# A change to a kernel

A Trainium2 kernel in Tile for eight cores. Each change is traced through the code before it is run; then its result is given, and at the end why.

## The inputs

From the reference program:

~~~python
D_MODEL = 1024
BATCH = 1
SEQ = 256
DEPTH = 2
CHUNK = 64
D_MIX = D_MODEL
N_SUB = 3
EPS = 1e-6
D_FF = ((8 * D_MODEL // 3 + 127) // 128) * 128
M_HEADS = 4
M_DQK = D_MODEL // 16
M_DV = D_MODEL // 8
M_WIDTH = M_HEADS * M_DV
GATE_CAP = 15.0
CONV_WIDTH = D_MODEL // 4
CONV_K = 3
A_HEADS = 4
A_KV_HEADS = 2
A_GROUP = A_HEADS // A_KV_HEADS
A_DH = D_MODEL // 16
A_WIDTH = A_HEADS * A_DH
WINDOW = 128
WIN_CHUNKS = WINDOW // CHUNK
N_BUCKETS = 32
MAX_DISTANCE = 128
SPLIT_SIZES = (M_HEADS * M_DQK, M_HEADS * M_DQK, M_WIDTH, M_HEADS, M_HEADS, M_WIDTH,
               CONV_WIDTH, CONV_WIDTH, CONV_WIDTH,
               A_HEADS * A_DH, A_KV_HEADS * A_DH, A_KV_HEADS * A_DH)
P_IN = sum(SPLIT_SIZES)
kernel_name = 'hybrid_mlstm_conv_swa_block'
_drawn_inputs = setup_float32
def setup_float32(seed: int = 0) -> dict:
    key = jax.random.key(0)
    ks = jax.random.split(key, 18)
    f32 = jnp.float32
    D = D_MODEL
    def nrm(k, shape, scale):
        return jax.random.normal(k, shape, f32) * scale
    return {
        'x': nrm(ks[0], (BATCH, SEQ, D), 1.0),
        'c': nrm(ks[1], (BATCH, D), 1.0),
        'ada_w': nrm(ks[2], (DEPTH, D, N_SUB * 3 * D), 0.5 * D ** -0.5),
        'ada_b': nrm(ks[3], (DEPTH, N_SUB * 3 * D), 0.01),
        'norm_pre': 1.0 + nrm(ks[4], (DEPTH, N_SUB, D), 0.05),
        'norm_post': 1.0 + nrm(ks[5], (DEPTH, N_SUB, D), 0.05),
        'ffn_w_gate': nrm(ks[6], (DEPTH, 2, D, D_FF), D ** -0.5),
        'ffn_w_up': nrm(ks[7], (DEPTH, 2, D, D_FF), D ** -0.5),
        'ffn_w_down': nrm(ks[8], (DEPTH, 2, D_FF, D), D_FF ** -0.5),
        'w_in': nrm(ks[9], (DEPTH, D, P_IN), D ** -0.5),
        'mlstm_igate_bias': nrm(ks[10], (DEPTH, M_HEADS), 0.1),
        'mlstm_fgate_bias': jnp.linspace(3.0, 6.0, M_HEADS, dtype=f32)[None, :]
                            + nrm(ks[11], (DEPTH, M_HEADS), 0.1),
        'mlstm_head_norm': 1.0 + nrm(ks[12], (DEPTH, M_WIDTH), 0.05),
        'conv_w': nrm(ks[13], (DEPTH, CONV_K, CONV_WIDTH), CONV_K ** -0.5),
        'attn_sinks': nrm(ks[14], (DEPTH, A_HEADS), 0.5),
        'rel_bias_table': nrm(ks[15], (N_BUCKETS, A_HEADS), 0.5),
        'w_out': nrm(ks[16], (DEPTH, D_MIX, D), D_MIX ** -0.5),
    }
def setup_float32(seed=0):
    import zlib
    import numpy as np
    out = dict(_drawn_inputs(seed))
    spreads = {}
    factors = {'mlstm_igate_bias': 64.0, 'attn_sinks': 8.0}
    for name, (base, spread) in spreads.items():
        noise = np.random.default_rng([zlib.crc32(name.encode()), seed]).standard_normal(out[name].shape)
        drawn = base * np.exp(spread * noise) if base else spread * noise
        out[name] = jnp.asarray(drawn.astype(out[name].dtype))
    for name, factor in factors.items():
        out[name] = (out[name] * factor).astype(out[name].dtype)
    return out
def setup_inputs():
    return {k: jnp.asarray(v).astype(jnp.bfloat16) for k, v in setup_float32(0).items()}
~~~

## The kernel

This version passes the check below. Lines that stand in the diff are not repeated here, as marked.

~~~python
import ml_dtypes
import numpy as np
import concourse.bass as bass
from concourse import mybir
BF = mybir.dt.bfloat16
F32 = mybir.dt.float32
I32 = mybir.dt.int32
A = mybir.AluOpType
AF = mybir.ActivationFunctionType
AX = mybir.AxisListType
RG = [list(range(8))]
EPS = 1e-6
NB = 2
T = 128
DFF = 2816
FS = DFF // 8
FBLK = [(0, 128), (128, 128), (256, 96)]
MAGIC = float(0x5F3759DF)
def input_shard_spec():
    c = ("core_a", "core_b", "hbm")
    return {
# ... lines 22 to 27 stand in the diff
    large = 8 + (np.log(np.maximum(n, 1) / 8) / np.log(128 / 8) * 8).astype(np.int32)
    large = np.minimum(large, 15)
    return (rel > 0).astype(np.int32) * 16 + np.where(n < 8, n, large)
def _consts():
    ident = np.eye(128, dtype=np.float32)
    s = np.arange(128)
    tri = np.where(s[:, None] > s[None, :], 1e30, 0.0).astype(np.float32)
    i = np.arange(128)[:, None]
    j = np.arange(256)[None, :]
    kc, qc = j // 64 - 2, i // 64
    amask = np.where((kc == qc) | (kc == qc - 1), 0.0, -1e30).astype(np.float32)
    rel = np.arange(384) - 255
    oh = (np.arange(32)[:, None] == _bucket(rel)[None, :]).astype(np.float32)
    return ident, tri, amask, oh
def kernel(tc, ins, outs):
    nc = tc.nc
    V, S, PE, SP, G = nc.vector, nc.scalar, nc.tensor, nc.sync, nc.gpsimd
    out = outs[0]
    pid = nc.partition_id()
    own = bass.ds(pid * 128, 128)
    from contextlib import ExitStack
    with ExitStack() as es:
        cst = es.enter_context(tc.sbuf_pool(name="cst", bufs=1))
        wk = es.enter_context(tc.sbuf_pool(name="wk", bufs=2))
        psp = es.enter_context(tc.psum_pool(name="psp", bufs=1))
        drp = nc.dram_tensor("bias_scratch", [2, 128, 384], BF)
        def bank(tag, bufs, dt=F32):
            return psp.tile([128, 512 if dt == F32 else 1024], dt, name="ps_" + tag, tag=tag, bufs=bufs)
        def pa():
            return bank("A", 3)
        def pb():
            return bank("B", 2)
        def py_():
            return bank("Y", 2)
        c_id, c_tri, c_am, c_oh = _consts()
        identf = cst.tile([128, 128], F32, name="identf")
        trim = cst.tile([128, 128], F32, name="trim")
        am = cst.tile([128, 256], F32, name="am")
# ... lines 66 to 95 stand in the diff
            wu.append(cst.tile([128, 8, FS], BF, name=f"wu{s}"))
# ... lines 97 to 115 stand in the diff
        sk = cst.tile([128, 2, 2], F32, name="sk")
        tb_ = cst.tile([32, 2], BF, name="tb_")
        h4 = pid % 4
        g2 = pid % 2
        for l in range(2):
            S.dma_start(out=gb_b[:, l, 0:1], in_=ins["mlstm_igate_bias"][l:l + 1, bass.ds(h4, 1)].to_broadcast([128, 1]))
# ... lines 122 to 137 stand in the diff
                    ld(128, 128, pid * 128 + (1800 - 512))
                    ld(256, 128, pid * 128 + (2056 - 512))
                with c2.Else():
                    ld(0, 128, pid * 128 + (2312 - 768))
# ... lines 142 to 222 stand in the diff
                inc = cc.remote_dma_broadcast_einops(dst, src, remote_sem=r, repeat="R p f -> S p R f")
                cc.wait_inc(r, inc, acquire=[dst])
        def alltoall(dst, src):
            with tc.collective(replica_groups=RG, shared_outs=[dst], sems=1) as cc:
# ... lines 227 to 311 stand in the diff
        Gc = [cst.tile([128, 256], F32, name=f"Gc{l}") for l in range(2)]
        Mx = [cst.tile([128, 256], F32, name=f"Mx{l}") for l in range(2)]
        acol = [cst.tile([128, 2], F32, name=f"acol{l}") for l in range(2)]
        uc = [cst.tile([128, 258], F32, name=f"uc{l}") for l in range(2)]
        akT = [cst.tile([128, 256], BF, name=f"akT{l}") for l in range(2)]
# ... lines 317 to 325 stand in the diff
            for h in range(2):
                p = pa()
                PE.matmul(p[:, 0:384], lhsT=tb_[:, h:h + 1].to_broadcast([32, 128]), rhs=ohb[:], start=True, stop=True)
                rb = wk.tile([128, 384], BF, name="rb")
                V.tensor_copy(rb[:], p[:, 0:384])
                S.dma_start(out=drp[h], in_=rb[:])
                bb = wk.tile([128, 256], BF, name="bb")
                src = bass.AP(drp, h * 128 * 384 + 127, [[383, 128], [1, 256]])
                S.dma_start(out=bb[:], in_=src)
                V.tensor_tensor(bias[:, h], bb[:], am[:], op=A.add)
        def make_wrep(l):
# ... lines 337 to 372 stand in the diff
            V.scalar_tensor_tensor(jk[:], ab[:], 1.0, identf[:], op0=A.mult, op1=A.mult, accum_out=acol[l][:, b:b + 1])
# ... lines 374 to 394 stand in the diff
                PE.matmul(pc[:, 0:128], lhsT=kT[l][:, j * 128:j * 128 + 128], rhs=qT[:], start=True, stop=True)
                V.scalar_tensor_tensor(P[:, j], pc[:, 0:128], 0.125, D[:, j], op0=A.mult, op1=A.mult)
            pn = pa()
            pd = pa()
            for j in range(b + 1):
                PE.matmul(pn[:, 0:128], lhsT=vv[l][:, j], rhs=P[:, j], start=j == 0, stop=j == b)
            for j in range(b + 1):
                PE.matmul(pd[:, 0:128], lhsT=ones[:], rhs=P[:, j], start=j == 0, stop=j == b)
            sn = wk.tile([128, 128], BF, name="sn")
            S.activation(sn[:], pn[:, 0:128], AF.Square)
            pm = pa()
            PE.matmul(pm[:, 0:128], lhsT=o128[:], rhs=sn[:], start=True, stop=True)
            da = wk.tile([128, 128], F32, name="da")
            S.activation(da[:], pd[:, 0:128], AF.Abs)
            V.tensor_tensor(da[:], da[:], fl[:], op=A.max)
            V.scalar_tensor_tensor(da[:], da[:], EPS, da[:], op0=A.mult, op1=A.mult)
# ... lines 411 to 453 stand in the diff
            first = True
            for h in range(2):
                pc = pa()
                PE.matmul(pc[:, 0:nk], lhsT=qz[:, h], rhs=akT[l][:, 0:nk], start=True, stop=True)
                ss = wk.tile([128, 256], F32, name="ss")
                V.scalar_tensor_tensor(ss[:, 0:nk], pc[:, 0:nk], 0.125, bias[:, h, j0:256], op0=A.mult, op1=A.add)
                m = wk.tile([128, 4], F32, name="m")
                V.tensor_reduce(m[:, 0:1], ss[:, 0:nk], axis=AX.X, op=A.max)
                V.tensor_scalar(m[:, 1:2], m[:, 0:1], sk[:, l, h:h + 1], -1.0, op0=A.max, op1=A.mult)
                rr = wk.tile([128, 4], F32, name="rr")
                S.activation(ss[:, 0:nk], ss[:, 0:nk], AF.Exp, bias=m[:, 1:2], accum_out=rr[:, 0:1])
                S.activation(rr[:, 1:2], sk[:, l, h:h + 1], AF.Exp, bias=m[:, 1:2])
                V.tensor_tensor(rr[:, 2:3], rr[:, 0:1], rr[:, 1:2], op=A.add)
                V.reciprocal(rr[:, 3:4], rr[:, 2:3])
                pp = wk.tile([128, 256], BF, name="pp")
                V.tensor_scalar(pp[:, 0:nk], ss[:, 0:nk], rr[:, 3:4], None, op0=A.mult)
                pt = bank("T", 1, BF)
                for j in range(b + 1):
                    PE.transpose(pt[:, j * 128:j * 128 + 128], pp[:, j * 128:j * 128 + 128], ident[:])
                pT = wk.tile([128, 256], BF, name="pT")
                V.tensor_copy(pT[:, 0:nk], pt[:, 0:nk])
                for j in range(b + 1):
                    c0 = 64 if h == 0 else 0
                    PE.matmul(po[:, 0:128], lhsT=vz[l][:, j, c0:c0 + 128], rhs=pT[:, j * 128:j * 128 + 128], start=first, stop=h == 1 and j == b)
                    first = False
# ... lines 479 to 552 stand in the diff
~~~

## The check

Each version is built for the chip and then run in the instruction-level simulator with its race detector on. The run must end, and the outputs must be finite and agree with the reference within bounds. A version can fail by a data race, a semaphore race, a deadlock, NaN or inf, wrong values, a read of memory that it has not written, or a refusal by the build. The simulator fills memory that was never written with NaN and refuses most reads of bytes that still belong to an earlier tile. Tile gives a tile its slot at its first write; tiles of one tag take their slots in the order in which the code first writes them, while other ready work may be reordered; a deadlock over slots is found when the kernel is built.

## Change 1, to the kernel above

~~~diff
--- before.py
+++ after.py
@@ -22,6 +22,7 @@
         "ffn_w_gate": (None, None, None, c),
         "ffn_w_up": (None, None, None, c),
         "ffn_w_down": (None, None, c, None),
+        "w_out": (None, c, None),
     }
 def _bucket(rel):
     n = np.abs(rel)
@@ -66,30 +67,42 @@
         ohb = cst.tile([32, 384], BF, name="ohb")
         ident = cst.tile([128, 128], BF, name="ident")
         ones = cst.tile([128, 128], BF, name="ones")
-        sixt = cst.tile([128, 128], BF, name="sixt")
+        o1024 = cst.tile([128, 128], BF, name="o1024")
         o128 = cst.tile([128, 128], BF, name="o128")
-        scol = cst.tile([128, 4], BF, name="scol")
         onesf = cst.tile([128, 128], F32, name="onesf")
         zerof = cst.tile([128, 128], F32, name="zerof")
-        cT = cst.tile([128, 8], BF, name="cT")
+        kc = cst.tile([128, 2], F32, name="kc")
+        V.memset(kc[:, 0:1], EPS)
+        V.memset(kc[:, 1:2], 15.0)
+        chain = []
+        def load(out, in_):
+            d = SP.dma_start(out=out, in_=in_)
+            chain.append(d)
+            if len(chain) > 14:
+                tc.add_manual_dep(
+                    d.ins, chain[-3].ins.name,
+                    mybir.DependencyInfo(mybir.DependencyClass.Sync, mybir.DependencyReason.DATA),
+                    reason="pace",
+                )
         c8 = cst.tile([8, 128], BF, name="c8")
         S.dma_start(out=c8[:], in_=ins["c"].rearrange("a (k p) -> (a k) p", p=128))
-        S.dma_start(out=identf[:], in_=nc.inline_tensor(c_id, name="k_ident")[:, :])
-        vr = cst.tile([38, 128], BF, name="vr")
-        S.dma_start(out=vr[0:18], in_=ins["ada_b"].rearrange("l (j f) -> (l j) f", f=1024)[:, own])
-        S.dma_start(out=vr[18:24], in_=ins["norm_pre"].rearrange("l s f -> (l s) f")[:, own])
-        S.dma_start(out=vr[24:30], in_=ins["norm_post"].rearrange("l s f -> (l s) f")[:, own])
-        S.dma_start(out=vr[30:32], in_=ins["mlstm_head_norm"][:, bass.ds((pid % 4) * 128, 128)])
-        S.dma_start(out=vr[32:38], in_=ins["conv_w"].rearrange("l k f -> (l k) f")[:, bass.ds((pid % 2) * 128, 128)])
-        adw = [cst.tile([128, 8, 9, 128], BF, name=f"adw{l}") for l in range(2)]
-        def load_ada(l, j):
-            SP.dma_start(out=adw[l][:, :, j], in_=ins["ada_w"][l].rearrange("(k p) (j f) -> p k j f", p=128, f=1024)[:, :, j, own])
-        for j in range(3):
-            load_ada(0, j)
-        xo = cst.tile([128, 2, 128], BF, name="xo")
-        SP.dma_start(out=xo[:], in_=ins["x"][0].rearrange("(b p) f -> p b f", p=128)[:, :, own])
-        xfull = cst.tile([128, 2, 1024], BF, name="xfull")
-        SP.dma_start(out=xfull[:], in_=ins["x"][0].rearrange("(b p) f -> p b f", p=128))
+        S.dma_start(out=ident[:], in_=nc.inline_tensor(c_id.astype(ml_dtypes.bfloat16), name="k_ident")[:, :])
+        xs = cst.tile([32, 1024], BF, name="xs")
+        for b in range(NB):
+            S.dma_start(out=xs[b * 16:b * 16 + 16], in_=ins["x"][0, bass.ds(pid * 16 + b * 128, 16)])
+        vr0 = cst.tile([96, 128], BF, name="vr0")
+        vr1 = cst.tile([80, 128], BF, name="vr1")
+        vr2 = cst.tile([72, 128], BF, name="vr2")
+        S.dma_start(out=vr0[0:48], in_=ins["norm_pre"].rearrange("l s (k p) -> (l s k) p", p=128))
+        S.dma_start(out=vr0[48:96], in_=ins["norm_post"].rearrange("l s (k p) -> (l s k) p", p=128))
+        S.dma_start(out=vr1[0:72], in_=ins["ada_b"][0].rearrange("(k p) -> k p", p=128))
+        adw = [cst.tile([128, 3, 8, 384], BF, name=f"adw{l}") for l in range(2)]
+        def load_ada(l, i):
+            src = ins["ada_w"][l].rearrange("(k p) f -> p k f", p=128)
+            for hk in range(2):
+                k = slice(hk * 4, hk * 4 + 4)
+                load(adw[l][:, i, k], src[:, k, bass.ds(pid * 384 + i * 3072, 384)])
+        load_ada(0, 0)
         wg, wu, wd = [], [], []
         for s in range(4):
             wg.append(cst.tile([128, 8, FS], BF, name=f"wg{s}"))
@@ -97,19 +110,20 @@
             wd.append(cst.tile([128, 3, 1024], BF, name=f"wd{s}"))
         def load_ffn(s):
             l, i = divmod(s, 2)
-            SP.dma_start(out=wg[s][:], in_=ins["ffn_w_gate"][l, i].rearrange("(k p) f -> p k f", p=128))
-            SP.dma_start(out=wu[s][:], in_=ins["ffn_w_up"][l, i].rearrange("(k p) f -> p k f", p=128))
-            SP.dma_start(out=wd[s][:, 0:2], in_=ins["ffn_w_down"][l, i, 0:256].rearrange("(k p) f -> p k f", p=128))
-            SP.dma_start(out=wd[s][0:96, 2], in_=ins["ffn_w_down"][l, i, 256:352])
+            for w, n in ((wg, "ffn_w_gate"), (wu, "ffn_w_up")):
+                for hk in range(2):
+                    k = slice(hk * 4, hk * 4 + 4)
+                    load(w[s][:, k], ins[n][l, i].rearrange("(k p) f -> p k f", p=128)[:, k])
+            load(wd[s][:, 0:2], ins["ffn_w_down"][l, i, 0:256].rearrange("(k p) f -> p k f", p=128))
+            load(wd[s][0:96, 2], ins["ffn_w_down"][l, i, 256:352])
         load_ffn(0)
+        S.dma_start(out=vr1[72:74], in_=ins["mlstm_head_norm"][:, bass.ds((pid % 4) * 128, 128)])
+        S.dma_start(out=vr1[74:80], in_=ins["conv_w"].rearrange("l k f -> (l k) f")[:, bass.ds((pid % 2) * 128, 128)])
+        S.dma_start(out=vr2[:], in_=ins["ada_b"][1].rearrange("(k p) -> k p", p=128))
+        S.dma_start(out=identf[:], in_=nc.inline_tensor(c_id, name="k_identf")[:, :])
         S.dma_start(out=trim[:], in_=nc.inline_tensor(c_tri, name="k_tri")[:, :])
         S.dma_start(out=am[:], in_=nc.inline_tensor(c_am, name="k_am")[:, :])
         S.dma_start(out=ohb[:], in_=nc.inline_tensor(c_oh.astype(ml_dtypes.bfloat16), name="k_oh")[:, :])
-        for j in range(3, 9):
-            load_ada(0, j)
-        win = [cst.tile([128, 8, 384], BF, name=f"win{l}") for l in range(2)]
-        w8 = [cst.tile([128, 8, 8], BF, name=f"w8{l}") for l in range(2)]
-        wo = [cst.tile([128, 8, 128], BF, name=f"wo{l}") for l in range(2)]
         gb = cst.tile([128, 2, 2], F32, name="gb")
         gb_b = cst.tile([128, 2, 2], BF, name="gb_b")
         sk_b = cst.tile([128, 2, 2], BF, name="sk_b")
@@ -122,16 +136,19 @@
             S.dma_start(out=gb_b[:, l, 1:2], in_=ins["mlstm_fgate_bias"][l:l + 1, bass.ds(h4, 1)].to_broadcast([128, 1]))
             S.dma_start(out=sk_b[:, l], in_=ins["attn_sinks"][l:l + 1, bass.ds(g2 * 2, 2)].to_broadcast([128, 2]))
         S.dma_start(out=tb_[:], in_=ins["rel_bias_table"][:, bass.ds(g2 * 2, 2)])
+        win = [cst.tile([128, 8, 384], BF, name=f"win{l}") for l in range(2)]
+        w8 = [cst.tile([128, 8, 8], BF, name=f"w8{l}") for l in range(2)]
+        wo = [cst.tile([128, 1024], BF, name=f"wo{l}") for l in range(2)]
         def load_win(l):
             src = ins["w_in"][l].rearrange("(k p) f -> p k f", p=128)
             def ld(c0, n, off):
                 SP.dma_start(out=win[l][:, :, c0:c0 + n], in_=src[:, :, bass.ds(off, n)])
-            SP.dma_start(out=w8[l][:], in_=src[:, :, 1024:1032])
+            load(w8[l][:], src[:, :, 1024:1032])
             with tc.If(pid < 4) as c1:
                 ld(0, 64, pid * 64)
                 ld(64, 64, pid * 64 + 256)
-                ld(128, 128, pid * 128 + 512)
-                ld(256, 128, pid * 128 + 1032)
+                ld(128, 128, pid * 128 + 1032)
+                ld(256, 128, pid * 128 + 512)
             with c1.Else():
                 with tc.If(pid < 6) as c2:
                     ld(0, 128, pid * 128 + (1544 - 512))
@@ -142,81 +159,47 @@
                     ld(128, 64, pid * 64 + (2568 - 384))
                     ld(192, 64, pid * 64 + (2568 - 384))
                     ld(256, 64, pid * 64 + (2696 - 384))
-            SP.dma_start(out=wo[l][:], in_=ins["w_out"][l].rearrange("(k p) f -> p k f", p=128)[:, :, own])
+                    ld(320, 64, pid * 64 + (2696 - 384))
+            load(wo[l][:], ins["w_out"][l])
         load_win(0)
+        load_ada(0, 1)
+        load_ada(0, 2)
         load_ffn(1)
-        for j in range(9):
-            load_ada(1, j)
+        for i in range(3):
+            load_ada(1, i)
         load_ffn(2)
         load_win(1)
         load_ffn(3)
-        V.tensor_copy(ident[:], identf[:])
         V.memset(ones[:], 1.0)
-        V.memset(sixt[:], 1.0 / 16)
+        V.memset(o1024[:], 1.0 / 1024)
         V.memset(o128[:], 1.0 / 128)
         V.memset(onesf[:], 1.0)
         V.memset(zerof[:], 0.0)
-        V.memset(scol[:, 0:1], 1.0)
-        V.memset(scol[:, 1:2], 1.0)
-        V.memset(scol[:, 2:3], 2.0 / 16)
-        V.memset(scol[:, 3:4], 1.0 / 256)
+        def sigmoid(o, x, scale=-1.0):
+            S.activation(o, x, AF.Exp, scale=scale)
+            S.activation(o, o, AF.Ln, bias=1.0)
+            S.activation(o, o, AF.Exp, scale=-1.0)
+        cT = cst.tile([128, 8], BF, name="cT")
         pt = bank("T", 1, BF)
         PE.transpose(pt[:, 0:8], c8[:], ident[0:8, 0:8])
-        S.activation(cT[:], pt[:, 0:8], AF.Silu)
-        pt = bank("T", 1, BF)
-        PE.transpose(pt[:, 0:38], vr[:], ident[0:38, 0:38])
-        vc = cst.tile([128, 38], F32, name="vc")
-        V.tensor_copy(vc[:], pt[:, 0:38])
-        for l in range(2):
-            for i in (0, 2):
-                col = 24 + 3 * l + i
-                V.tensor_scalar(vc[:, col:col + 1], vc[:, col:col + 1], 0.5, None, op0=A.mult)
-        V.tensor_scalar(vc[:, 30:32], vc[:, 30:32], 0.5, None, op0=A.mult)
-        av = cst.tile([128, 6], F32, name="av")
-        bv = cst.tile([128, 6], F32, name="bv")
-        cv = cst.tile([128, 6], F32, name="cv")
-        def mods(s):
-            l, i = divmod(s, 3)
-            pm = py_()
-            for q in range(3):
-                j = 3 * i + q
-                for k in range(8):
-                    PE.matmul(pm[:, q:q + 1], lhsT=adw[l][:, k, j], rhs=cT[:, k:k + 1], start=k == 0, stop=k == 7)
-            mm = wk.tile([128, 3], F32, name="mm")
-            V.tensor_tensor(mm[:], pm[:, 0:3], vc[:, l * 9 + 3 * i:l * 9 + 3 * i + 3], op=A.add)
-            V.tensor_copy(bv[:, s:s + 1], mm[:, 0:1])
-            V.scalar_tensor_tensor(av[:, s:s + 1], mm[:, 1:2], 1.0, vc[:, 18 + s:19 + s], op0=A.add, op1=A.mult)
-            V.scalar_tensor_tensor(cv[:, s:s + 1], mm[:, 2:3], 1.0, vc[:, 24 + s:25 + s], op0=A.add, op1=A.mult)
-        def rsqrt16(v, nm):
-            i0 = wk.tile([128, 1], I32, name="rq_i" + nm)
-            y = wk.tile([128, 1], F32, name="rq_y" + nm)
-            w = wk.tile([128, 1], F32, name="rq_w" + nm)
-            y1 = wk.tile([128, 1], F32, name="rq_z" + nm)
-            w1 = wk.tile([128, 1], F32, name="rq_v" + nm)
-            y2 = wk.tile([128, 1], F32, name="rq_r" + nm)
-            V.tensor_single_scalar(i0[:], v[:].bitcast(I32), 1, op=A.arith_shift_right)
-            V.tensor_scalar(y[:].bitcast(I32), i0[:], -1.0, MAGIC, op0=A.mult, op1=A.add)
-            V.tensor_scalar(w[:], y[:], y[:], v[:], op0=A.mult, op1=A.mult)
-            V.scalar_tensor_tensor(y1[:], w[:], -3.0, y[:], op0=A.add, op1=A.mult)
-            V.tensor_scalar(w1[:], y1[:], y1[:], v[:], op0=A.mult, op1=A.mult)
-            V.scalar_tensor_tensor(y2[:], w1[:], -12.0, y1[:], op0=A.add, op1=A.mult)
-            return y2
-        xT = [cst.tile([128, 128], F32, name=f"xT{b}") for b in range(NB)]
-        sq0 = [cst.tile([128, 128], BF, name=f"sq0{b}") for b in range(NB)]
-        hsh = [None] * NB
-        def bcast(r, nm):
-            dg = wk.tile([128, 128], BF, name="dg" + nm)
-            V.tensor_scalar(dg[:], ident[:], r[:], None, op0=A.mult)
-            p = py_()
-            PE.matmul(p[:, 0:128], lhsT=sixt[:], rhs=dg[:], start=True, stop=True)
-            return p
-        def make_h(b, s, r2):
-            p = bcast(r2, "2")
-            u = wk.tile([128, 128], F32, name="hu")
-            V.tensor_tensor(u[:], xT[b][:], p[:, 0:128], op=A.mult)
-            hsh[b] = wk.tile([128, 128], BF, name=f"hsh{b}")
-            V.tensor_scalar(hsh[b][:], u[:], av[:, s:s + 1], bv[:, s:s + 1], op0=A.mult, op1=A.add)
-            S.activation(sq0[b][:], xT[b][:], AF.Square)
+        cf = wk.tile([128, 2, 8], F32, name="cf")
+        V.tensor_scalar(cf[:, 0], pt[:, 0:8], -80.0, None, op0=A.max)
+        sigmoid(cf[:, 1], cf[:, 0])
+        V.tensor_tensor(cT[:], pt[:, 0:8], cf[:, 1], op=A.mult)
+        vc0 = cst.tile([128, 96], F32, name="vc0")
+        vc1 = cst.tile([128, 80], F32, name="vc1")
+        vc2 = cst.tile([128, 72], F32, name="vc2")
+        def vtrans(vc, vr, n):
+            p = bank("T", 1, BF)
+            PE.transpose(p[:, 0:n], vr[0:n], ident[0:n, 0:n])
+            V.tensor_copy(vc[:, 0:n], p[:, 0:n])
+        vtrans(vc0, vr0, 96)
+        for q in (48, 64, 72, 88):
+            V.tensor_scalar(vc0[:, q:q + 8], vc0[:, q:q + 8], 0.5, None, op0=A.mult)
+        vtrans(vc1, vr1, 80)
+        av = cst.tile([128, 6, 8], F32, name="av")
+        bv = cst.tile([128, 6, 8], F32, name="bv")
+        cv = cst.tile([128, 6, 8], F32, name="cv")
         def gather(dst, src):
             with tc.collective(replica_groups=RG, shared_outs=[dst], sems=1) as cc:
                 (r,) = cc.sems
@@ -227,85 +210,104 @@
                 (r,) = cc.sems
                 inc = cc.remote_dma_broadcast_einops(dst, src, remote_sem=r, rearrange="R p S f -> S p R f")
                 cc.wait_inc(r, inc, acquire=[dst])
-        def tail(b, s, py):
-            c = cv[:, s:s + 1]
-            cy = wk.tile([128, 128], F32, name="cy")
-            V.tensor_scalar(cy[:], py[:, 0:128], c, None, op0=A.mult)
-            sq1 = wk.tile([128, 128], BF, name="sq1")
-            S.activation(sq1[:], py[:, 0:128], AF.Square)
-            pst = py_()
-            last = s == 5
-            PE.matmul(pst[:, 1:2], lhsT=sq1[:], rhs=scol[:, 1:2], start=True, stop=True)
-            if not last:
-                sq3 = wk.tile([128, 128], BF, name="sq3")
-                S.activation(sq3[:], py[:, 0:128], AF.Square, scale=c)
-                xc = wk.tile([128, 128], BF, name="xc")
-                V.tensor_tensor(xc[:], cy[:], xT[b][:], op=A.mult)
-                PE.matmul(pst[:, 0:1], lhsT=sq0[b][:], rhs=scol[:, 0:1], start=True, stop=True)
-                PE.matmul(pst[:, 3:4], lhsT=sq3[:], rhs=scol[:, 3:4], start=True, stop=True)
-                PE.matmul(pst[:, 2:3], lhsT=xc[:], rhs=scol[:, 2:3], start=True, stop=True)
-            n = 4
-            st = wk.tile([128, n], F32, name="st")
-            if last:
-                V.memset(st[:], 0.0)
-                V.tensor_copy(st[:, 1:2], pst[:, 1:2])
-            else:
-                V.tensor_copy(st[:], pst[:, 0:n])
-            sts = wk.tile([128, 8, n], F32, name=f"sts{b}")
-            gather(sts[:], st[:])
-            red = wk.tile([128, n], F32, name="red")
-            V.tensor_reduce(red[:], sts[:].rearrange("p r f -> p f r"), axis=AX.X, op=A.add)
-            v1 = wk.tile([128, 1], F32, name="v1")
-            V.tensor_scalar(v1[:], red[:, 1:2], 1.0 / 1024, EPS, op0=A.mult, op1=A.add)
-            r1 = rsqrt16(v1, "a")
-            p1 = bcast(r1, "1")
-            tt = wk.tile([128, 128], F32, name="tt")
-            V.tensor_tensor(tt[:], cy[:], p1[:, 0:128], op=A.mult)
+        def mods(subs):
+            n = len(subs)
+            pm = py_()
+            for x, s in enumerate(subs):
+                l, i = divmod(s, 3)
+                for q in range(3):
+                    col = x * 3 + q
+                    for k in range(8):
+                        PE.matmul(pm[:, col:col + 1], lhsT=adw[l][:, i, k, q * 128:q * 128 + 128], rhs=cT[:, k:k + 1], start=k == 0, stop=k == 7)
+            ms = wk.tile([128, 3 * n], F32, name=f"ms{subs[0]}", bufs=1)
+            V.tensor_copy(ms[:], pm[:, 0:3 * n])
+            mg = cst.tile([128, 8, 3 * n], F32, name=f"mg{subs[0]}")
+            gather(mg[:], ms[:])
+            for x, s in enumerate(subs):
+                l, i = divmod(s, 3)
+                vb = (vc1, vc2)[l]
+                mm = wk.tile([128, 8, 3], F32, name="mm")
+                V.tensor_tensor(mm[:], mg[:, :, x * 3:x * 3 + 3], vb[:, 24 * i:24 * i + 24].rearrange("p (r f) -> p r f", f=3), op=A.add)
+                m = mm[:].rearrange("p r f -> p (r f)")
+                V.tensor_copy(bv[:, s], m[:, 0:8])
+                V.scalar_tensor_tensor(av[:, s], m[:, 8:16], 1.0, vc0[:, 8 * s:8 * s + 8], op0=A.add, op1=A.mult)
+                V.scalar_tensor_tensor(cv[:, s], m[:, 16:24], 1.0, vc0[:, 48 + 8 * s:56 + 8 * s], op0=A.add, op1=A.mult)
+        xT = [cst.tile([128, 8, 16], F32, name=f"xT{b}") for b in range(NB)]
+        hsh = [None] * NB
+        def bk(v):
+            return v.unsqueeze(2).to_broadcast([128, 8, 16])
+        def tk(v):
+            return v.unsqueeze(1).to_broadcast([128, 8, 16])
+        def rms(src, nm):
+            sq = wk.tile([128, 8, 16], BF, name="sq" + nm)
+            S.activation(sq[:], src, AF.Square)
+            p = py_()
+            for k in range(8):
+                PE.matmul(p[:, 0:16], lhsT=o1024[:], rhs=sq[:, k], start=k == 0, stop=k == 7)
+            r = wk.tile([128, 16], F32, name="rs" + nm)
+            S.activation(r[:], p[:, 0:16], AF.Ln, bias=kc[:, 0:1])
+            S.activation(r[:], r[:], AF.Exp, scale=-0.5)
+            return r
+        def make_h(b, s):
+            xa = wk.tile([128, 8, 16], F32, name="xa")
+            r = rms(xT[b][:], "b")
+            V.tensor_tensor(xa[:], xT[b][:], bk(av[:, s]), op=A.mult)
+            u = wk.tile([128, 8, 16], F32, name="hu")
+            V.tensor_tensor(u[:], xa[:], tk(r[:]), op=A.mult)
+            hsh[b] = wk.tile([128, 8, 16], BF, name=f"hsh{b}")
+            V.tensor_tensor(hsh[b][:], u[:], bk(bv[:, s]), op=A.add)
+        ysrc = [None] * NB
+        def P2(b, s):
+            yr = wk.tile([128, 8, 128], BF, name=f"yr{b}", tag=f"rx{b}")
+            alltoall(yr[:], ysrc[b][:])
+            py = py_()
+            for r in range(8):
+                PE.matmul(py[:, 0:128], lhsT=ident[:], rhs=yr[:, r], start=r == 0, stop=r == 7)
+            pyv = py[:, 0:128].rearrange("p (k t) -> p k t", k=8)
+            r1 = rms(pyv, "a")
+            cy = wk.tile([128, 8, 16], F32, name="cy")
+            V.tensor_tensor(cy[:], pyv, bk(cv[:, s]), op=A.mult)
+            tt = wk.tile([128, 8, 16], F32, name="tt")
+            V.tensor_tensor(tt[:], cy[:], tk(r1[:]), op=A.mult)
             V.tensor_tensor(xT[b][:], xT[b][:], tt[:], op=A.add)
-            if last:
-                return
-            t1 = wk.tile([128, 1], F32, name="t1")
-            V.tensor_scalar(t1[:], red[:, 3:4], r1[:], red[:, 2:3], op0=A.mult, op1=A.add)
-            t2 = wk.tile([128, 1], F32, name="t2")
-            V.tensor_scalar(t2[:], t1[:], r1[:], red[:, 0:1], op0=A.mult, op1=A.add)
-            v2 = wk.tile([128, 1], F32, name="v2")
-            V.tensor_scalar(v2[:], t2[:], 1.0 / 1024, EPS, op0=A.mult, op1=A.add)
-            r2 = rsqrt16(v2, "b")
-            make_h(b, s + 1, r2)
-        ysrc = [None] * NB
-        mix = [None] * NB
+            if s < 5:
+                make_h(b, s + 1)
+        def down(b, blocks, w):
+            ys = wk.tile([128, 8, 8, 16], BF, name=f"ys{b}", bufs=1)
+            ps = [pb(), pb()]
+            nk = len(blocks)
+            for k, (wt, rhs) in enumerate(blocks):
+                for hb in range(2):
+                    for jj in range(4):
+                        fb = hb * 4 + jj
+                        PE.matmul(ps[hb][:, jj * 128:jj * 128 + 128], lhsT=wt(fb), rhs=rhs, start=k == 0 and jj == 0, stop=k == nk - 1, skip_group_check=True)
+            for hb in range(2):
+                dst = ys[:, :, hb * 4:hb * 4 + 4, :].rearrange("p s j i -> p j s i")
+                src = ps[hb][:].rearrange("p (j s i) -> p j s i", j=4, s=8)
+                if hb == 0:
+                    S.copy(dst, src)
+                else:
+                    V.tensor_copy(dst, src)
+            ysrc[b] = ys[:].rearrange("p s j i -> p s (j i)")
+        def hblk(hT, k):
+            return hT[:, :, k * 16:k * 16 + 16]
         def ffn1(b, s, f):
             hT = wk.tile([128, 8, 128], BF, name=f"hT{b}", tag=f"rx{b}")
-            gather(hT[:], hsh[b][:])
+            gather(hT[:], hsh[b][:].rearrange("p k t -> p (k t)"))
             act = wk.tile([128, 3, 128], BF, name="act")
             for j, (o, n) in enumerate(FBLK):
                 p = pa()
                 for q, w in enumerate((wg[f], wu[f])):
                     for k in range(8):
-                        PE.matmul(p[0:n, q * 128:q * 128 + 128], lhsT=w[:, k, o:o + n], rhs=hT[:, k], start=k == 0, stop=k == 7)
-                sl = wk.tile([128, 128], BF, name="sl")
-                S.activation(sl[0:n], p[0:n, 0:128], AF.Silu)
-                V.tensor_tensor(act[0:n, j], sl[0:n], p[0:n, 128:256], op=A.mult)
-            ys = wk.tile([128, 8, 128], BF, name=f"ys{b}", bufs=1)
-            for hb in range(2):
-                p = pb()
-                for jj in range(4):
-                    fb = hb * 4 + jj
-                    for k, (o, n) in enumerate(FBLK):
-                        PE.matmul(p[:, jj * 128:jj * 128 + 128], lhsT=wd[f][0:n, k, fb * 128:fb * 128 + 128], rhs=act[0:n, k], start=k == 0, stop=k == 2)
-                dst = ys[:, hb * 4:hb * 4 + 4].rearrange("p a f -> p (a f)")
-                if hb == 0:
-                    S.copy(dst, p[:])
-                else:
-                    V.tensor_copy(dst, p[:])
-            ysrc[b] = ys
-        def ffn2(b, s):
-            yr = wk.tile([128, 8, 128], BF, name=f"yr{b}", tag=f"rx{b}")
-            alltoall(yr[:], ysrc[b][:])
-            py = py_()
-            for r in range(8):
-                PE.matmul(py[:, 0:128], lhsT=ident[:], rhs=yr[:, r], start=r == 0, stop=r == 7)
-            tail(b, s, py)
+                        PE.matmul(p[0:n, q * 128:q * 128 + 128], lhsT=w[:, k, o:o + n], rhs=hblk(hT, k), start=k == 0, stop=k == 7)
+                gc = wk.tile([128, 128], F32, name="gc")
+                V.tensor_scalar(gc[0:n], p[0:n, 0:128], -80.0, None, op0=A.max)
+                sg = wk.tile([128, 128], F32, name="sg")
+                sigmoid(sg[0:n], gc[0:n])
+                gu = wk.tile([128, 128], F32, name="gu")
+                V.tensor_tensor(gu[0:n], gc[0:n], p[0:n, 128:256], op=A.mult)
+                V.tensor_tensor(act[0:n, j], gu[0:n], sg[0:n], op=A.mult)
+            down(b, [((lambda fb, k=k, n=n: wd[f][0:n, k, fb * 128:fb * 128 + 128]), act[0:n, k]) for k, (o, n) in enumerate(FBLK)], None)
         wrep = [cst.tile([128, 2, 8, 128], BF, name=f"wrep{l}") for l in range(2)]
         kT = [cst.tile([64, 256], BF, name=f"kT{l}") for l in range(2)]
         vv = [cst.tile([128, 2, 128], BF, name=f"vv{l}") for l in range(2)]
@@ -317,9 +319,8 @@
         vz = [cst.tile([128, 2, 192], BF, name=f"vz{l}") for l in range(2)]
         bias = cst.tile([128, 2, 256], F32, name="bias")
         def mixer_setup():
-            V.tensor_scalar(gb[:], gb_b[:], 1.0 / 15, None, op0=A.mult)
+            V.tensor_copy(gb[:], gb_b[:])
             V.tensor_copy(sk[:], sk_b[:])
-            vh = V.partition_id() % 4
             for l in range(2):
                 G.memset(uc[l][:, 0:2], 0.0)
                 G.memset(vz[l][:], 0.0)
@@ -337,36 +338,34 @@
             for q in range(2):
                 for k in range(8):
                     V.tensor_copy(wrep[l][:, q, k], w8[l][:, k, bass.ds(h4 + 4 * q, 1)].to_broadcast([128, 128]))
-        def proj(p, lo, n, w, c0, hT):
-            for k in range(8):
-                PE.matmul(p[0:n, lo:lo + 128], lhsT=w[:, k, c0:c0 + n], rhs=hT[:, k], start=k == 0, stop=k == 7)
-        def projT(p, lo, n, w, c0, hT):
-            for k in range(8):
-                PE.matmul(p[:, lo:lo + n], lhsT=hT[:, k], rhs=w[:, k, c0:c0 + n], start=k == 0, stop=k == 7)
-        def mlstm(b, l, hT, mx):
+        def proj(b, l, hT):
             w = win[l]
-            tb = slice(b * 128, b * 128 + 128)
             pg = pa()
             for q in range(2):
                 for k in range(8):
-                    PE.matmul(pg[:, q * 128:q * 128 + 128], lhsT=wrep[l][:, q, k], rhs=hT[:, k], start=k == 0, stop=k == 7)
+                    PE.matmul(pg[:, q * 128:q * 128 + 128], lhsT=wrep[l][:, q, k], rhs=hblk(hT, k), start=k == 0, stop=k == 7)
+            p12 = pa()
+            for q in range(2):
+                for k in range(8):
+                    PE.matmul(p12[:, q * 128:q * 128 + 128], lhsT=w[:, k, q * 128:q * 128 + 128], rhs=hblk(hT, k), start=k == 0, stop=k == 7)
+            p3 = pa()
+            for k in range(8):
+                PE.matmul(p3[:, 0:128], lhsT=w[:, k, 256:384], rhs=hblk(hT, k), start=k == 0, stop=k == 7)
+            return pg, p12, p3
+        def mlstm(b, l, pg, p12, p3, mx):
+            tb = slice(b * 128, b * 128 + 128)
             th = wk.tile([128, 2, 128], F32, name="th")
-            for q in (1, 0):
-                S.activation(th[:, q], pg[:, q * 128:q * 128 + 128], AF.Tanh, scale=1.0 / 15, bias=gb[:, l, q:q + 1])
-            po = pa()
-            proj(po, 0, 128, w, 256, hT)
-            to = wk.tile([128, 128], F32, name="to")
-            S.activation(to[:], po[:, 0:128], AF.Tanh, scale=0.5)
-            gs = wk.tile([128, 128], F32, name="gs")
-            V.tensor_scalar(gs[:], to[:], 1.0, vc[:, 30 + l:31 + l], op0=A.add, op1=A.mult)
-            ee = wk.tile([128, 128], F32, name="ee")
-            S.activation(ee[:], th[:, 1], AF.Exp, scale=-15.0)
+            for q in range(2):
+                V.tensor_scalar(th[:, q], pg[:, q * 128:q * 128 + 128], gb[:, l, q:q + 1], -600.0, op0=A.add, op1=A.max)
+            sigmoid(th[:], th[:], scale=-2.0 / 15)
             sp = wk.tile([128, 128], F32, name="spl")
-            S.activation(sp[:], ee[:], AF.Ln, bias=1.0)
+            S.activation(sp[:], th[:, 1], AF.Exp, scale=-30.0, bias=kc[:, 1:2])
+            S.activation(sp[:], sp[:], AF.Ln, bias=1.0)
+            V.tensor_scalar(th[:, 0], th[:, 0], 30.0, -15.0, op0=A.mult, op1=A.add)
             gi = 0.0 if b == 0 else Gc[l][:, 127:128]
             V.tensor_tensor_scan(Gc[l][:, tb], onesf[:], sp[:], gi, op0=A.mult, op1=A.add)
             ab = wk.tile([128, 128], F32, name="ab")
-            V.scalar_tensor_tensor(ab[:], th[:, 0], 15.0, Gc[l][:, tb], op0=A.mult, op1=A.add)
+            V.tensor_tensor(ab[:], th[:, 0], Gc[l][:, tb], op=A.add)
             mi = -1e30 if b == 0 else Mx[l][:, 127:128]
             V.tensor_tensor_scan(Mx[l][:, tb], zerof[:], ab[:], mi, op0=A.add, op1=A.max)
             jk = wk.tile([128, 128], F32, name="jk")
@@ -374,21 +373,24 @@
             mt = wk.tile([128, 128], F32, name="mt")
             V.tensor_tensor(mt[:], Mx[l][:, tb], trim[:], op=A.add)
             D = wk.tile([128, 2, 128], F32, name="D")
-            S.activation(D[:, b], mt[:], AF.Exp, scale=-1.0, bias=acol[l][:, b:b + 1])
             if b == 1:
                 S.activation(D[:, 0], Mx[l][:, tb], AF.Exp, scale=-1.0, bias=acol[l][:, 0:1])
+            S.activation(D[:, b], mt[:], AF.Exp, scale=-1.0, bias=acol[l][:, b:b + 1])
             fl = wk.tile([128, 128], F32, name="fl")
             V.tensor_tensor(fl[:], Gc[l][:, tb], Mx[l][:, tb], op=A.subtract)
             S.activation(fl[:], fl[:], AF.Exp)
-            pq = pa()
-            proj(pq, 0, 64, w, 0, hT)
-            proj(pq, 128, 64, w, 64, hT)
             qT = wk.tile([64, 128], BF, name="qT")
-            V.tensor_copy(qT[:], pq[0:64, 0:128])
-            V.tensor_copy(kT[l][:, tb], pq[0:64, 128:256])
-            pv = pa()
-            projT(pv, 0, 128, w, 128, hT)
-            V.tensor_copy(vv[l][:, b], pv[:, 0:128])
+            V.tensor_copy(qT[:], p12[0:64, 0:128])
+            V.tensor_copy(kT[l][:, tb], p12[64:128, 0:128])
+            vf = wk.tile([128, 128], BF, name="vf")
+            V.tensor_copy(vf[:], p3[:, 0:128])
+            vt = bank("T", 1, BF)
+            PE.transpose(vt[:, 0:128], vf[:], ident[:])
+            V.tensor_copy(vv[l][:, b], vt[:, 0:128])
+            gs = wk.tile([128, 128], F32, name="gs")
+            V.tensor_scalar(gs[:], p12[:, 128:256], -80.0, None, op0=A.max)
+            sigmoid(gs[:], gs[:])
+            V.tensor_scalar(gs[:], gs[:], vc1[:, 72 + l:73 + l], None, op0=A.mult)
             P = wk.tile([128, 2, 128], BF, name="P")
             for j in range(b + 1):
                 pc = pa()
@@ -411,43 +413,32 @@
             V.tensor_tensor(da[:], da[:], pm[:, 0:128], op=A.add)
             S.activation(da[:], da[:], AF.Ln)
             S.activation(da[:], da[:], AF.Exp, scale=-0.5)
-            o1 = wk.tile([128, 128], F32, name="o1")
-            V.tensor_tensor(o1[:], pn[:, 0:128], da[:], op=A.mult)
-            V.tensor_tensor(mx[:], o1[:], gs[:], op=A.mult)
-        def conv(b, l, hT, mx):
-            w = win[l]
+            V.tensor_tensor(gs[:], pn[:, 0:128], gs[:], op=A.mult)
+            V.tensor_tensor(mx[:], da[:], gs[:], op=A.mult)
+        def conv(b, l, pg, p12, p3, mx):
             o = 2 + b * 128
-            pc = pa()
-            proj(pc, 0, 128, w, 256, hT)
-            px = pa()
-            proj(px, 0, 128, w, 128, hT)
-            xs = wk.tile([128, 128], F32, name="xs")
-            S.copy(xs[:], pc[:, 0:128])
+            x_ = wk.tile([128, 128], F32, name="xsc")
+            S.copy(x_[:], p3[:, 0:128])
             u = uc[l]
-            V.tensor_tensor(u[:, o:o + 128], px[:, 0:128], xs[:], op=A.mult)
-            pbb = pa()
-            proj(pbb, 0, 128, w, 0, hT)
-            cw = 32 + 3 * l
+            V.tensor_tensor(u[:, o:o + 128], p12[:, 128:256], x_[:], op=A.mult)
+            cw = 74 + 3 * l
             y = wk.tile([128, 128], F32, name="yc")
-            V.tensor_scalar(y[:], u[:, o:o + 128], vc[:, cw + 2:cw + 3], None, op0=A.mult)
-            V.scalar_tensor_tensor(y[:], u[:, o - 1:o + 127], vc[:, cw + 1:cw + 2], y[:], op0=A.mult, op1=A.add)
-            V.scalar_tensor_tensor(y[:], u[:, o - 2:o + 126], vc[:, cw:cw + 1], y[:], op0=A.mult, op1=A.add)
-            V.tensor_tensor(mx[:], pbb[:, 0:128], y[:], op=A.mult)
-        def attn(b, l, hT, mx):
-            w = win[l]
+            V.tensor_scalar(y[:], u[:, o:o + 128], vc1[:, cw + 2:cw + 3], None, op0=A.mult)
+            V.scalar_tensor_tensor(y[:], u[:, o - 1:o + 127], vc1[:, cw + 1:cw + 2], y[:], op0=A.mult, op1=A.add)
+            V.scalar_tensor_tensor(y[:], u[:, o - 2:o + 126], vc1[:, cw:cw + 1], y[:], op0=A.mult, op1=A.add)
+            V.tensor_tensor(mx[:], p12[:, 0:128], y[:], op=A.mult)
+        def attn(b, l, pg, p12, p3, mx):
             tb = slice(b * 128, b * 128 + 128)
-            pq = pa()
-            proj(pq, 0, 128, w, 0, hT)
             qz = wk.tile([128, 2, 128], BF, name="qz")
             V.memset(qz[:], 0.0)
-            V.tensor_copy(qz[0:64, 0], pq[0:64, 0:128])
-            V.tensor_copy(qz[64:128, 1], pq[64:128, 0:128])
-            pk = pa()
-            proj(pk, 0, 128, w, 128, hT)
-            S.copy(akT[l][:, tb], pk[:, 0:128])
-            pv = pa()
-            projT(pv, 0, 64, w, 256, hT)
-            S.copy(vz[l][:, b, 64:128], pv[:, 0:64])
+            V.tensor_copy(qz[0:64, 0], p12[0:64, 0:128])
+            V.tensor_copy(qz[64:128, 1], p12[64:128, 0:128])
+            S.copy(akT[l][:, tb], p12[:, 128:256])
+            vf = wk.tile([128, 128], BF, name="vf")
+            V.tensor_copy(vf[:], p3[:, 0:128])
+            vt = bank("T", 1, BF)
+            PE.transpose(vt[:, 0:128], vf[:], ident[:])
+            S.copy(vz[l][:, b, 64:128], vt[:, 0:64])
             nk = 128 * (b + 1)
             j0 = 256 - nk
             po = pb()
@@ -479,74 +470,55 @@
             V.tensor_copy(mx[:], po[:, 0:128])
         def mix1(b, s, l):
             hT = wk.tile([128, 8, 128], BF, name=f"hT{b}", tag=f"rx{b}")
-            gather(hT[:], hsh[b][:])
+            gather(hT[:], hsh[b][:].rearrange("p k t -> p (k t)"))
+            ps = proj(b, l, hT)
             mx = wk.tile([128, 128], BF, name=f"mx{b}")
             with tc.If(pid < 4) as c1:
-                mlstm(b, l, hT, mx)
+                mlstm(b, l, *ps, mx)
             with c1.Else():
                 with tc.If(pid < 6) as c2:
-                    conv(b, l, hT, mx)
+                    conv(b, l, *ps, mx)
                 with c2.Else():
-                    attn(b, l, hT, mx)
-            mix[b] = mx
-        def mix2(b, s, l):
-            mT = wk.tile([128, 8, 128], BF, name=f"mT{b}", tag=f"rx{b}")
-            gather(mT[:], mix[b][:])
-            py = py_()
-            for k in range(8):
-                PE.matmul(py[:, 0:128], lhsT=wo[l][:, k], rhs=mT[:, k], start=k == 0, stop=k == 7)
-            tail(b, s, py)
-        mods(0)
+                    attn(b, l, *ps, mx)
+            down(b, [((lambda fb: wo[l][:, fb * 128:fb * 128 + 128]), mx[:])], None)
+        mods([0])
+        px = bank("T", 1, BF)
+        for k in range(8):
+            PE.transpose(px[:, k * 32:k * 32 + 32], xs[:, k * 128:k * 128 + 128], ident[0:32, 0:32])
         for b in range(NB):
-            pt = bank("T", 1, BF)
-            PE.transpose(pt[:, 0:128], xo[:, b], ident[:])
-            V.tensor_copy(xT[b][:], pt[:, 0:128])
-            jk = wk.tile([128, 1024], BF, name="jkx", bufs=1)
-            sx = wk.tile([128, 1], F32, name="sx")
-            S.activation(jk[:], xfull[:, b], AF.Square, accum_out=sx[:])
-            v = wk.tile([128, 1], F32, name="v2")
-            V.tensor_scalar(v[:], sx[:], 1.0 / 1024, EPS, op0=A.mult, op1=A.add)
-            make_h(b, 0, rsqrt16(v, "b"))
+            V.tensor_copy(xT[b][:], px[:, 0:256].rearrange("p (k b t) -> p k b t", k=8, b=2)[:, :, b])
+            make_h(b, 0)
         def P1(b, s):
             l, i = divmod(s, 3)
             if i == 1:
                 mix1(b, s, l)
             else:
                 ffn1(b, s, 2 * l + i // 2)
-        def P2(b, s):
-            l, i = divmod(s, 3)
-            if i == 1:
-                mix2(b, s, l)
-            else:
-                ffn2(b, s)
         P1(0, 0)
-        mods(1)
+        vtrans(vc2, vr2, 72)
         for s in range(6):
             if s > 0:
                 P2(1, s - 1)
             P1(1, s)
             if s == 0:
+                mods([1, 2])
                 mixer_setup()
                 make_wrep(0)
-            if s == 1:
-                mods(2)
             if s == 2:
                 make_wrep(1)
-                mods(3)
-            if s == 3:
-                mods(4)
-                mods(5)
+                mods([3, 4, 5])
             P2(0, s)
             if s < 5:
                 P1(0, s + 1)
         P2(1, 5)
         for b in range(NB):
-            xb = wk.tile([128, 128], BF, name="xb")
+            xb = wk.tile([128, 8, 16], BF, name="xb")
             V.tensor_copy(xb[:], xT[b][:])
             pt = bank("T", 1, BF)
-            PE.transpose(pt[:, 0:128], xb[:], ident[:])
-            xt = wk.tile([128, 128], BF, name="xt")
-            V.tensor_copy(xt[:], pt[:, 0:128])
-            og = wk.tile([128, 8, 128], BF, name=f"og{b}", tag=f"rx{b}")
-            gather(og[:], xt[:])
-            SP.dma_start(out=out[0, b * 128:b * 128 + 128].rearrange("p (r f) -> p r f", r=8), in_=og[:])
+            for k in range(8):
+                PE.transpose(pt[0:16, k * 128:k * 128 + 128], xb[:, k], ident[:])
+            xt = wk.tile([16, 1024], BF, name="xt")
+            V.tensor_copy(xt[:], pt[0:16, 0:1024])
+            og = adw[b][0:16].rearrange("p a k f -> p (a k f)")[:, 0:8192].rearrange("p (r f) -> p r f", r=8)
+            gather(og, xt[:])
+            SP.dma_start(out=out[0, b * 128:b * 128 + 128].rearrange("(r i) f -> i r f", i=16), in_=og)
~~~

### Trace

1. Hunks in order.
- Shard spec: `w_out` gains `(None, c, None)`.
- Constants: `o1024`, `kc`; paced `load`; `xs` [32,1024]; `vr0/vr1/vr2`; `adw` recut to [128,3,8,384].
- FFN loads in halves; row loads of `vr1`, `vr2`.
- `win` columns reordered; `wo` is [128,1024].
- `sigmoid` from Exp/Ln; `vtrans` on tag T; `mods` now holds a gather.
- `rms`, `make_h`, `P2`, `down` (tag B, `ys`) replace `tail`; token sharding, 16 rows per batch half.
- `proj` holds three tag A tiles ahead of the `If`; `mlstm`, `conv` and `attn` read them.
- Tail: output gathered into `adw[b]`.

2. Input layout. `xs[b*16:b*16+16]` takes x rows pid*16+b*128 onward. Transpose k writes `px[:, k*32:k*32+32]`, column b*16+t, and the view `(k b t)` with `[:, :, b]` gives [128,8,16]. Last trip k=7 ends at column 256. Each element pair is 4-byte aligned, as the Trainium skill's PSUM page asks of 2-byte transposes. `xT[p,k,t]` is feature k*128+p of token r*16+t.

3. Does `mods` pick the right columns? Core r loads columns r*384+i*3072, 384 wide. Part q is global block 3r+q. After the gather, `mm` flattened (r f) runs over blocks 0..23: 0:8 shift, 8:16 scale, 16:24 gate. The bias slice `vb[:, 24*i:24*i+24]` has the same order. `vc2` is written by `vtrans(vc2, vr2, 72)` before `mods([3, 4, 5])`. Halved columns 48, 64, 72, 88 are s=0,2,3,5, the FFN subs. Each column's group of eight matmuls finishes before the next starts, so a later start clears bits but no data.

4. `vr1`: rows 0:72 ada, 72:74 head norm, 74:80 conv, all 80 rows written. Reads use `72 + l` and `74 + 3 * l`. `vr0` rows 0:48 and 48:96 are complete; `vr2` has all 72.

5. Is `down` a broken accumulation? `start=k == 0 and jj == 0`. For FFN, hb=0,k=0: jj=0 starts and clears the whole bank over all four quadrants; jj=1,2,3 find clear bits and overwrite their own 128 columns; k=1 and k=2 (96 rows) add. The second bank is the same. For the mixer nk=1, each column is written once. The PSUM page names exactly this idiom for disjoint columns: a start only on the first matmul in the bank. Tile keeps the matmuls into one bank of one PSUM tile in queue order as traced, so none goes ahead of jj=0. This holds.

6. Exchange. `down` output is [feature, token]; `p (j s i)` goes to `ys[p, s, j, i]`. `alltoall` sends slot s to core s, and `yr[:, r]` has (j i), summed by identity into `py`. `pyv` is (k t), matching `xT`. `hT[p, r, (k t)]` via `hblk` yields [128, 8, 16], tokens r*16+t in causal order, as the scans require.

7. Row-sharded `w_out`: `ins["w_out"][l]` is 128 rows, partition = mix feature of the core. mLSTM is pid 0–3, conv 4–5, attn 6–7, matching the 512/256/256 rows if shard order equals pid. FFN sums never depended on that order, so earlier code does not prove it. The shard-to-pid mapping is not printed; it remains a risk.

8. Numerics. `sigmoid` clamps at -80, so exp(80)≈5.5e34 is finite. For gates, -600 × -2/15 = 80. `th[:,0]` becomes 30σ-15 = 15·tanh(x/15). The forget exponent is -30σ+15 through `kc[:, 1:2]`, at most exp(15). `gb` is now unscaled, added before the 2/15. `kc` is filled by memsets at the top. Head norm lost its 0.5 because σ replaces (tanh+1). All finite.

9. `win` columns. mLSTM: q at 0, k at 64, o at 128, v at 256. `kT` copies `p12[64:128]` to partitions 0:64, one input, aligned quadrants. Conv keeps its columns. Attn duplicates k in 128:256 and v in 256:384; without the new line at 320 the last 64 columns would be unwritten, but `ld(320, 64, ...)` fills them. The transposed `vt[:, 0:64]` gives v.

10. Tag A, three slots. `proj` fills pg, p12, p3 outside the `If`. Inside, `mlstm` writes pc, then pn, pd and pm: pn is read last by `V.tensor_tensor(gs[:], pn[:, 0:128], ...)`. In one branch's execution order the reads of pg, p3 and p12 are all ahead of the first pc write (`th`, `vf`, `qT`, `kT`, `gs`), so along a taken path three slots suffice. In `attn`, likewise, `qz`, `akT` and `vf` read before pc.
Question: does another branch's reading of p12 keep its slot? If the release waits for readers in the `Else` too, the mLSTM branch would stall: pn and pd cannot both get slots. Releases depend on all accessors, but how an accessor in an untaken branch counts is not printed, and the Trainium skill does not say. This is the most serious open risk; the printed order itself forms no cycle on any path.

11. Tags B, T, Y. `attn`'s po is read by `mx` before `down` takes two banks. T has one slot; each use is copied out before the next write. In `P2`, py and the rms bank fill Y's two; py frees after `cy`, so `make_h` proceeds.

12. Remote write into `adw[b]`. The gather's destination is listed in `shared_outs`, and all eight ranks run it outside any branch. Its last local readers are the `mods` matmuls; batch 0's view covers adw[0] partitions 0:16, 8192 of 9216 columns. A peer must learn that those reads ended; the destination listed to the collective carries that ready state. Output rows r*16+i match `"(r i) f -> i r f"`.

13. Pacing: from the fifteenth load, each depends on `chain[-3]`, two loads earlier; dependencies only point back. Space: `xfull` (4 KiB) and `jkx` leave, `xs` and a wider `xt` come in; no sum made.

14. Weighing. Accumulation, layouts, gate algebra and tail gather close. Two items remain open: slot release across branches (a build deadlock if it fails, met first) and the shard order of `w_out`. Neither is shown to fail by a printed line. The riskiest new access is the pc write after `proj` has filled tag A; in `mlstm` the `gs` read of p12 precedes it. The forecast is a pass, with deadlock as the main alternative.

Verdict before the run: it passes the check (chance of passing: 64 in 100).

### Result

The version deadlocked.

~~~text
concourse.bass_interp.DeadlockException: Deadlock detected!
Tile ps_A_856 (needed by I-857, InstMatmult from kernel.py::397) is waiting for a slot of tag 'A' of pool 'psp' (bufs=3); all of that tag's slots are held by ps_A_773, ps_A_790, ps_A_807.
If the tiles on a line above must be live at the same time, raise bufs= for their tag or give some of them another tag.
Core 0, ins I-858, InstTensorScalarPtr from kernel.py::398 deadlocked waiting for instruction I-857, InstMatmult from kernel.py::397 to complete in instruction I-858
Core 0, ins I-861, InstMatmult from kernel.py::402 deadlocked waiting for instruction I-858, InstTensorScalarPtr from kernel.py::398 to complete in instruction I-861
Core 0, ins I-861, InstMatmult from kernel.py::402 deadlocked waiting for instruction I-857, InstMatmult from kernel.py::397 to start in instruction I-861
Core 0, ins I-862, InstMatmult from kernel.py::404 deadlocked waiting for instruction I-858, InstTensorScalarPtr from kernel.py::398 to complete in instruction I-862
Core 0, ins I-862, InstMatmult from kernel.py::404 deadlocked waiting for instruction I-861, InstMatmult from kernel.py::402 to start in instruction I-862
Core 0, ins I-864, InstActivation from kernel.py::406 deadlocked waiting for instruction I-861, InstMatmult from kernel.py::402 to complete in instruction I-864
Core 0, ins I-864, InstActivation from kernel.py::406 deadlocked waiting for instruction I-857, InstMatmult from kernel.py::397 to start in instruction I-864
Core 0, ins I-866, InstMatmult from kernel.py::408 deadlocked waiting for instruction I-864, InstActivation from kernel.py::406 to complete in instruction I-866
Core 0, ins I-866, InstMatmult from kernel.py::408 deadlocked waiting for instruction I-862, InstMatmult from kernel.py::404 to start in instruction I-866
Core 0, ins I-868, InstActivation from kernel.py::410 deadlocked waiting for instruction I-862, InstMatmult
~~~

## Trying a fix

Step 10's open question is the fault: `pc` (`ps_A_856`, line 397) needs a slot while 773, 790, 807, likely `pg`, `p12`, `p3`, are accessed in arms and therefore stay held past the `If`. Even the first `pc` stalls, before `pn` and `pd`. Copying all three before the `If` frees them.

~~~diff
--- before.py
+++ after.py
@@ -352,5 +352,9 @@
             for k in range(8):
                 PE.matmul(p3[:, 0:128], lhsT=w[:, k, 256:384], rhs=hblk(hT, k), start=k == 0, stop=k == 7)
-            return pg, p12, p3
+            pj = wk.tile([128, 640], F32, name="pj", bufs=1)
+            S.copy(pj[:, 0:256], pg[:, 0:256])
+            V.tensor_copy(pj[:, 256:512], p12[:, 0:256])
+            V.tensor_copy(pj[:, 512:640], p3[:, 0:128])
+            return pj[:, 0:256], pj[:, 256:512], pj[:, 512:640]
         def mlstm(b, l, pg, p12, p3, mx):
             tb = slice(b * 128, b * 128 + 128)
~~~

The three banks are now read only ahead of the `If`, so `pc`, `pn`, `pd` and `pm` find slots inside the arm. F32 copies leave the values unchanged, and all readers slice them as before. The new tile takes 2,560 bytes per partition with one buffer, which appears to fit although space is tight. Other risks are faults that this one hid, mainly the gather into a view of `adw[b]` and the `w_out` shard order; a pass stays more likely. Chance of passing: 69 in 100.

The patched version passed the check.

The pass confirms that freeing the three banks ahead of the `If` cures the fault; the patched version was not run on a chip. The one patch in `proj` also serves `attn`, whose own `pc` takes tag A, so no other place needs mending. It keeps the hoisted projections but gives up arms reading PSUM directly, and `pj` has `bufs=1`, so the next call's copies wait for the earlier arm's reads.

## Why change 1 failed

The deciding rule is Tile's: a tile is released only after all its accessors, and an `If` block is scheduled as one unit that outside instructions cannot enter. A tile written ahead of the block and read in any arm therefore keeps its slot through every arm, and an arm that asks for the same full tag waits for a release that comes only after the join. Before change 1 each projection tile was taken inside the arm that read it, so its release could come inside that arm.

On a chip. The build stops while the instructions are being ordered, so no program exists and nothing reaches a chip.

The trace in hindsight. Step 10 found the place and asked the right question, then left it open, and step 14 forecast a pass. It judged slots by execution: "along a taken path three slots suffice". The scheduler places all arms when it builds, so the path that a core takes frees nothing. The step had the accessor rule in hand, and `pg`, `p12` and `p3`, written ahead of the `If` and read in the mlstm arm, keep all three slots held throughout that arm, while its `pc` needs one. That count alone shows the deadlock, so step 14's "Neither is shown to fail by a printed line" is false for the slots, and so is step 10's "the printed order itself forms no cycle on any path".

Its fallback put the stall at `pn` and `pd`; the message puts it at a `pc`, with all three slots held.

The other open item, the shard order of `w_out` in step 7, is no fault for this check: the patched version keeps that code and its values agree with the reference.

To carry over. When a change moves the first write of pooled tiles ahead of an If whose arms read them, count those tiles as held for the whole If, and check that the tiles of that tag that an arm itself needs live at the same time fit in the slots left.
